# A change to a kernel

A Trainium2 kernel in raw Bass. Each change is traced through the code before it is run; then its result is given, and at the end why.

## The inputs

From the reference program:

~~~python
D_MODEL = 1024
BATCH = 1
SEQ = 2048
DEPTH = 1
D_LRU = D_MODEL // 2
D_CM = D_MODEL - D_LRU
D_MIX = D_LRU + D_CM
LRU_HEADS = 8
LRU_HEAD_DIM = D_LRU // LRU_HEADS
CM_GROUPS = 8
CONV_SHORT = 4
CONV_LONG = 31
LRU_C = 8.0
D_FF = ((8 * D_MODEL + 3 * 256 - 1) // (3 * 256)) * 256
D_IN = 2 * D_LRU + 2 * D_CM
EPS = 1e-6
kernel_name = "hymba_style_rglru_conformer_hybrid"
_drawn_inputs = setup_inputs
def setup_inputs(seed: int = 0) -> dict:
    key = jax.random.key(seed)
    ks = jax.random.split(key, 24)
    f32 = jnp.float32
    def nrm(k, shape, fan_in, scale=1.0):
        return jax.random.normal(k, shape, f32) * (scale * fan_in ** -0.5)
    def gain(k, shape):
        return 1.0 + 0.05 * jax.random.normal(k, shape, f32)
    def bias(k, shape):
        return 0.02 * jax.random.normal(k, shape, f32)
    u = jax.random.uniform(ks[9], (DEPTH, D_LRU), f32, 0.9, 0.999)
    a0 = u ** (1.0 / LRU_C)
    lru_lambda = jnp.log(a0) - jnp.log1p(-a0)
    return {
        "x": jax.random.normal(ks[0], (BATCH, SEQ, D_MODEL), f32),
        "norm_mix": gain(ks[1], (DEPTH, D_MODEL)),
        "w_in": nrm(ks[2], (DEPTH, D_MODEL, D_IN), D_MODEL),
        "conv4_w": nrm(ks[3], (DEPTH, CONV_SHORT, D_LRU), CONV_SHORT),
        "conv4_b": bias(ks[4], (DEPTH, D_LRU)),
        "gate_a_w": nrm(ks[5], (DEPTH, LRU_HEADS, LRU_HEAD_DIM, LRU_HEAD_DIM), LRU_HEAD_DIM),
        "gate_a_b": bias(ks[6], (DEPTH, D_LRU)),
        "gate_x_w": nrm(ks[7], (DEPTH, LRU_HEADS, LRU_HEAD_DIM, LRU_HEAD_DIM), LRU_HEAD_DIM),
        "gate_x_b": bias(ks[8], (DEPTH, D_LRU)),
        "lru_lambda": lru_lambda,
        "dw31_w": nrm(ks[10], (DEPTH, CONV_LONG, D_CM), CONV_LONG),
        "dw31_b": bias(ks[11], (DEPTH, D_CM)),
        "cm_ln_g": gain(ks[12], (DEPTH, D_CM)),
        "cm_ln_b": bias(ks[13], (DEPTH, D_CM)),
        "out_norm_lru": gain(ks[14], (DEPTH, D_LRU)),
        "out_norm_cm": gain(ks[15], (DEPTH, D_CM)),
        "w_out": nrm(ks[16], (DEPTH, D_MIX, D_MODEL), D_MIX, 0.5),
        "norm_ffn": gain(ks[17], (DEPTH, D_MODEL)),
        "w_gate": nrm(ks[18], (DEPTH, D_MODEL, D_FF), D_MODEL),
        "w_up": nrm(ks[19], (DEPTH, D_MODEL, D_FF), D_MODEL),
        "w_down": nrm(ks[20], (DEPTH, D_FF, D_MODEL), D_FF, 0.5),
        "norm_final": gain(ks[21], (D_MODEL,)),
    }
def setup_inputs(seed=0):
    import zlib
    import numpy as np
    out = dict(_drawn_inputs(seed))
    spreads = {}
    factors = {'gate_a_b': 8.0,
     'gate_x_b': 8.0,
     'dw31_b': 4.316,
     'cm_ln_g': 2.988,
     'cm_ln_b': 8.0,
     'out_norm_lru': 4.092,
     'out_norm_cm': 3.473,
     'norm_ffn': 3.088}
    for name, (base, spread) in spreads.items():
        noise = np.random.default_rng([zlib.crc32(name.encode()), seed]).standard_normal(out[name].shape)
        drawn = base * np.exp(spread * noise) if base else spread * noise
        out[name] = __import__('jax').numpy.asarray(drawn.astype(out[name].dtype))
    for name, factor in factors.items():
        out[name] = (out[name] * factor).astype(out[name].dtype)
    return out
~~~

## The kernel

This version passes the check below. Parts that the changes do not touch are left out, as marked.

~~~python
from contextlib import ExitStack
import concourse.bass as bass
from concourse import mybir
ALU = mybir.AluOpType
ACT = mybir.ActivationFunctionType
F32 = mybir.dt.float32
F32R = mybir.dt.float32r
BF16 = mybir.dt.bfloat16
P = 128
TILE = 512
KIB = 1024
EPS = 1e-6
LRU_C = 8.0
SCRATCH = 1024
def hybrid_block(nc, x, norm_mix, w_in, conv4_w, conv4_b, gate_a_w, gate_a_b, gate_x_w, gate_x_b,
                 lru_lambda, dw31_w, dw31_b, cm_ln_g, cm_ln_b, out_norm_lru, out_norm_cm,
                 w_out, norm_ffn, w_gate, w_up, w_down, norm_final, out):
    S, D = x.shape[1], x.shape[2]
    CH = conv4_b.shape[1]
    NJ = CH // P
    KD = D // P
    F = w_gate.shape[2]
    TAPS4, TAPS31 = conv4_w.shape[1], dw31_w.shape[1]
    HALF = 2 * TILE
    NH = S // HALF
    NS = HALF // TILE
    NT = S // P
    TPH = HALF // P
    UNITS = NH * NJ
    PPAIRS = 2 * UNITS
# ... lines 31 to 33 left out
    PAD4, PAD31 = TAPS4 - 1, TAPS31 - 1
    assert D == 2 * CH == 1024 and F % (2 * P) == 0 and S == NH * HALF and NH == 2
# ... lines 36 to 42 left out
    R_DW, R_DWB = 0, TAPS31
    R_C4 = R_DWB + 1
# ... lines 45 to 49 left out
    hhi_scr = nc.dram_tensor("hhi_scr", [P, KD, HALF], F32).ap()
    hlo_scr = nc.dram_tensor("hlo_scr", [P, KD, HALF], F32).ap()
    x2_scr = nc.dram_tensor("x2_scr", [TPH, P, D], F32).ap()
    with ExitStack() as ctx:
        base = (nc.sbuf_base + 63) // 64 * 64
        def at(name, shape, dt, offset):
            return nc.alloc_sbuf_tensor_at(name, shape, dt, offset=base + offset)
        def sem(name):
            return ctx.enter_context(nc.semaphore(name))
        h_hi = at("h_hi", [P, KD, HALF], F32R, 0)
        h_lo = at("h_lo", [P, KD, HALF], F32R, 32 * KIB)
# ... lines 61 to 66 left out
        f_hi = [at(f"f_hi{b}", [P, HALF], F32R, (48 + 4 * b) * KIB) for b in range(2)]
        f_lo = [at(f"f_lo{b}", [P, HALF], F32R, (56 + 4 * b) * KIB) for b in range(2)]
        w_hi = [at(f"w_hi{s}", [P, 2, KD, P], F32R, (64 + 16 * s) * KIB) for s in range(2)]
        w_lo = [at(f"w_lo{s}", [P, 2, KD, P], F32R, (72 + 16 * s) * KIB) for s in range(2)]
        gel = [at(f"gel{s}", [P, HALF], F32, (96 + 4 * s) * KIB) for s in range(2)]
        cv = [at(f"cv{s}", [P, HALF], F32, (104 + 4 * s) * KIB) for s in range(2)]
        c_hi = at("c_hi", [P, HALF], F32R, 112 * KIB)
        c_lo = at("c_lo", [P, HALF], F32R, 116 * KIB)
        gw_hi = at("gw_hi", [P, NJ, 2, P], F32R, 120 * KIB)
        gw_lo = at("gw_lo", [P, NJ, 2, P], F32R, 124 * KIB)
        h2_hi = at("h2_hi", [P, KD, HALF], F32R, 64 * KIB)
        h2_lo = at("h2_lo", [P, KD, HALF], F32R, 96 * KIB)
        w_raw = [at(f"w_raw{s}", [P, 2, KD, P], F32, (128 + 8 * s) * KIB) for s in range(2)]
        t_hi = [at(f"t_hi{s}", [P, KD, P], F32R, (128 + 8 * s) * KIB) for s in range(2)]
        t_lo = [at(f"t_lo{s}", [P, KD, P], F32R, (132 + 8 * s) * KIB) for s in range(2)]
        uw = at("uw", [P, HALF], F32, 144 * KIB)
        su = at("su", [P, HALF], F32, 148 * KIB)
        ib = at("ib", [P, HALF], F32, 152 * KIB)
        sg = at("sg", [P, HALF], F32, 156 * KIB)
        dst = [at(f"dst{s}", [P, HALF], F32, (160 + 4 * s) * KIB) for s in range(2)]
        y_raw = [at(f"y_raw{n}", [P, KD, P], F32, o * KIB) for n, o in enumerate((90, 112, 144, 148))]
        y_hi = [at(f"y_hi{n}", [P, KD, P], F32R, o * KIB) for n, o in enumerate((104, 120, 152, 160))]
        y_lo = [at(f"y_lo{n}", [P, KD, P], F32R, o * KIB) for n, o in enumerate((96, 124, 156, 164))]
        wd_raw = at("wd_raw", [P, 2, D], F32, 144 * KIB)
# ... lines 91 to 97 stand in the diff
        nd = [at(f"nd{m}", [P, NJ, TILE], F32, o * KIB) for m, o in enumerate((168, 64, 144, 64))]
        nrs = [at(f"nrs{m}", [P, TILE], F32, o * KIB) for m, o in enumerate((176, 88, 94, 88))]
        ny = [at(f"ny{m}", [P, NJ, TILE], F32, o * KIB) for m, o in enumerate((200, 72, 152, 72))]
        nsq = [at(f"nsq{m}", [P, NJ, TILE], F32, o * KIB) for m, o in enumerate((208, 80, 160, 80))]
        g_row = at("g_row", [P, D], F32, 200 * KIB)
        gfin = at("gfin", [P, D], F32, 204 * KIB)
        hn = [at(f"hn{s}", [P, D], F32, (208 + 4 * s) * KIB) for s in range(2)]
        junk = at("junk", [P, D], BF16, 216 * KIB)
        o = 218 * KIB
        def small(name, n, dt=F32):
            nonlocal o
            t = at(name, [P, n], dt, o)
            o += (4 * n + 31) // 32 * 32
            return t
        ident = small("ident", P)
        mean_w = small("mean_w", P)
        par = small("par", NJ * NR)
        rate = small("rate", NJ)
        rate2 = small("rate2", NJ)
        sp = [small(f"sp{n}", NJ) for n in range(4)]
        ssq = small("ssq", NT)
        rstd = small("rstd", NT)
        rms = small("rms", 2 * NT)
        xh = small("xh", NJ * PAD4)
        gh = small("gh", NJ * PAD31)
        hl = small("hl", NJ)
        eps = small("eps", 1)
        one = small("one", 1)
        two = small("two", 1)
        assert base + o <= nc.sbuf_usable_end, (base, o)
        par_rows = hn[0]
        def col(j, r):
            return par[:, j * NR + r:j * NR + r + 1]
        ps = [ctx.enter_context(nc.psum_tensor(f"ps{b}", [P, TILE], F32)) for b in range(4)]
        acc = ctx.enter_context(nc.psum_tensor("acc", [P, HALF], F32))
        ps += [acc[:, 0:TILE], acc[:, TILE:HALF]]
        ps += [ctx.enter_context(nc.psum_tensor(f"ps{b}", [P, TILE], F32)) for b in (6, 7)]
        ps = [b[:, :] for b in ps]
        f32 = lambda ap: ap.bitcast(F32)
        s_par = sem("par_loaded")
        s_gw = sem("gate_weights_loaded")
        s_gmix = sem("g_row_loaded")
        s_gfin = sem("gfin_loaded")
        s_init = sem("pool_constants")
        s_part = sem("par_transposed")
        s_parc = sem("par_copied")
        s_rate = sem("rate_ready")
        s_dve = sem("dve_step")
        s_act = sem("act_step")
        s_gws = sem("gate_weights_split")
        s_x = [sem(f"x_loaded{s}") for s in range(3)]
        s_std = sem("std_ready")
        s_xn = sem("x_normed")
        s_hhi = sem("h_hi_ready")
        s_hlo = sem("h_lo_ready")
        s_aux_done = [sem(f"aux_done{b}") for b in range(2)]
        s_rr = sem("r_ready")
        s_w = [sem(f"w_loaded{s}") for s in range(2)]
        s_whi = sem("w_hi_ready")
        s_wlo = sem("w_lo_ready")
        s_pair = [sem(f"pair_done{b}") for b in range(4)]
        s_free = [sem(f"pair_free{b}") for b in range(4)]
        s_tap0 = sem("tap0_done")
        s_conv4 = sem("conv4_done")
        s_chi = sem("c_hi_ready")
        s_clo = sem("c_lo_ready")
# ... lines 164 to 170 stand in the diff
        s_root = sem("root_ready")
        s_a = sem("a_ready")
        s_ir = sem("i_ready")
        s_ic = sem("ic_done")
        s_sic = sem("sqrt_times_ic")
        s_h = sem("scan_done")
        s_hl = sem("last_state_kept")
        s_fin = sem("unit_final")
        s_dst = [sem(f"d_stored{s}") for s in range(2)]
        s_yst = [sem(f"y_stored{s}") for s in range(2)]
        s_nld = [sem(f"norm_loaded{m}") for m in range(S // TILE)]
        s_fold = sem("chunks_summed")
        s_mean = sem("mean_done")
        s_dc = sem("centred")
        s_sq = sem("squares_ready")
        s_var = sem("var_done")
        s_nstd = sem("ln_std")
# ... lines 188 to 202 left out
        s_xr = [sem(f"residual_loaded{n}") for n in range(4)]
        s_tr = [sem(f"turned{b}") for b in range(2)]
        s_std2 = sem("std2_ready")
        s_hn = sem("hn_ready")
        s_h2hi = sem("h2_hi_ready")
        s_h2lo = sem("h2_lo_ready")
        s_h2st = [sem(f"h2_stored{n}") for n in range(2)]
        s_x2st = [sem(f"x2_stored{n}") for n in range(2)]
        s_wd = sem("w_down_loaded")
        s_wdhi = sem("wd_hi_ready")
        s_wdlo = sem("wd_lo_ready")
        s_fhi = sem("f_hi_ready")
        s_flo = sem("f_lo_ready")
        s_h2ld = [sem(f"h2_reloaded{st}") for st in range(NS)]
        s_x2ld = sem("x2_reloaded")
        s_fstd = sem("final_std")
        s_o = sem("out_row_ready")
# ... lines 220 to 231 stand in the diff
        X_NORM_AT = (7, 8, 9, 10, 12, 13, 14, 15)
        X_LO_AT = (9, 10, 11, 12, 14, 15, 16, 17)
        CONV4_AT_LAST, SCAN_AT_LAST = 9, 11
        NORM_STEP = {2: 2, 3: 5}
        TURN_FIRST = {(1, 0, 0): 0, (1, 0, 4): 1, (1, 1, 0): 2, (1, 1, 4): 3}
        TURN_REST = {(0, 0, 1): 4, (0, 0, 5): 5, (0, 1, 1): 6, (0, 1, 5): 7}
        GATES_REST = (0, 0, 5)
        NORM_BETWEEN = (0, 1, 2)
        TURN_LAST = {(0, 0, 0): NT - 2, (0, 0, 7): NT - 1}
        def aux_x(g):
            return g if g < TPH else g + NS * (NJ - 1)
        def aux_g(u, st):
            return (TPH if u < NJ - 1 else NT) + NS * u + st
        FOLDS = [(0, "mean"), (0, "lru"), (0, "var"), (1, "var"), (1, "cm")]
        FOLDS += [(2, "mean"), (2, "var"), (2, "lru"), (3, "mean"), (2, "cm"), (3, "var"), (3, "lru"), (3, "cm")]
        def folded(m, what):
            return 2 * (FOLDS.index((m, what)) + 1)
        def yb(w):
            return w % 2 + 2 * (w // TPH)
        AUX_USES = NT + NS * UNITS
# ... lines 252 to 255 left out
        def w_out_gain(k):
            return col(k % NJ, R_ONL if k < NJ else R_ONC)
        block = ctx.enter_context(nc.Block())
        @block.sync
        def _(sp_):
            def load_pair_from(q, a, b):
                sp_.dma_start(w_raw[q % 2][:, 0], a).then_inc(s_w[q % 2], 16)
                sp_.dma_start(w_raw[q % 2][:, 1], b).then_inc(s_w[q % 2], 16)
            def load_pair(q):
                u, which = divmod(q, 2)
                j = u % NJ
                if q >= 2:
                    sp_.wait_ge(s_wlo, q - 1)
                c0 = 2 * CH * (1 - which) + j * P
                load_pair_from(q, w_in_r[:, :, c0:c0 + P], w_in_r[:, :, c0 + CH:c0 + CH + P])
            def load_x(g):
                if g >= 3:
                    sp_.wait_ge(s_aux_done[1], aux_x(g - 3) + 1)
# ... lines 274 to 280 stand in the diff
                sp_.wait_ge(s_fin, u + 1)
                sp_.dma_start(y_scr[j, :, h * HALF:(h + 1) * HALF], gel[u % 2][:, :]).then_inc(s_yst[u % 2], 16)
            load_x(0)
            sp_.dma_start(g_row[:, :], norm_mix.broadcast_to([P, D])).then_inc(s_gmix, 16)
            load_x(1)
            load_x(2)
            load_pair(0)
            rows = [(dw31_w[0], R_DW, TAPS31), (dw31_b, R_DWB, 1), (conv4_w[0], R_C4, TAPS4), (conv4_b, R_C4B, 1),
                    (gate_a_b, R_BA, 1), (gate_x_b, R_BX, 1), (lru_lambda, R_LAM, 1), (cm_ln_g, R_LNG, 1),
                    (cm_ln_b, R_LNB, 1), (out_norm_lru, R_ONL, 1), (out_norm_cm, R_ONC, 1)]
            for src, r, n in rows:
                sp_.dma_start(par_rows[r:r + n, 0:CH], src).then_inc(s_par, 16)
            sp_.wait_ge(s_init, 1)
            for g, w in enumerate((gate_a_w, gate_x_w)):
                for b in range(P // HD):
                    sp_.dma_start(gw_raw[b * HD:(b + 1) * HD, :, g, b * HD:(b + 1) * HD],
                                  w[0].rearrange("(j b) i o -> b i j o", b=P // HD)[b]).then_inc(s_gw, 16)
# ... lines 298 to 319 left out
            def load_raw(q):
                if q < PPAIRS:
                    load_pair(q)
                elif q < PPAIRS + WOQ:
# ... lines 324 to 346 left out
            for u in range(UNITS):
# ... lines 348 to 352 left out
                elif u == UNITS - 1:
# ... lines 354 to 378 left out
            sp_.dma_start(g_row[:, :], norm_ffn.broadcast_to([P, D])).then_inc(s_gmix, 16)
            sp_.dma_start(gfin[:, :], norm_final.rearrange("(a d) -> a d", a=1).broadcast_to([P, D])
# ... lines 381 to 383 left out
            store_d(UNITS - 1)
            store_y(UNITS - 1)
            load_residual(3)
            units_stored(UNITS)
# ... lines 388 to 432 left out
                        cols = slice(st * TILE, (st + 1) * TILE)
                        sp_.wait_ge(s_pair[2 * st + 1], PPAIRS + 2 * FI * (h + 1))
                        sp_.dma_start(f32(h2_hi[:, :, cols]), hhi_scr[:, :, cols]).then_inc(s_h2ld[st], 16)
                        sp_.dma_start(f32(h2_lo[:, :, cols]), hlo_scr[:, :, cols]).then_inc(s_h2ld[st], 16)
                for i in range(TPH):
                    n = h * TPH + i
                    sp_.wait_ge(s_o, n + 1)
                    sp_.dma_start(outr[HALVES[h] * TPH + i], hn[n % 2][:, :]).then_inc(s_ost[n % 2], 16)
                    if h + 1 < NH:
                        sp_.dma_start(x2[:, i], x2_scr[i]).then_inc(s_x2ld, 16)
            for n in range(2):
                sp_.wait_ge(s_ost[n], 16 * NT // 2)
        @block.gpsimd
        def _(pool):
            g = nc.gpsimd
            g.memset(gw_raw[:, :, :, :], 0.0).then_inc(s_init, 1)
            g.memset(ident[:, :], 0.0).then_inc(s_init, 1)
            g.memset(mean_w[:, :], 1.0 / CH).then_inc(s_init, 1)
            g.memset(eps[:, :], EPS).then_inc(s_init, 1)
            g.memset(one[:, :], 1.0).then_inc(s_init, 1)
            g.memset(two[:, :], 2.0).then_inc(s_init, 1)
            g.memset(xl[:, 0:PAD4], 0.0).then_inc(s_init, 1)
            g.memset(glu[0][:, 0:PAD31], 0.0).then_inc(s_init, 1)
            g.memset(glu[1][:, 0:PAD31], 0.0).then_inc(s_init, 1)
            pool.wait_ge(s_init, 9)
            g.affine_select(out=ident[:, :], in_=ident[:, :], compare_op=ALU.not_equal, fill=1.0, base=0,
                            pattern=[[-1, P]], channel_multiplier=1).then_inc(s_init, 1)
            def split_lo(q):
                pool.wait_ge(s_whi, q + 1)
                g.tensor_tensor(w_lo[q % 2][:, :, :, :], w_raw[q % 2][:, :, :, :], f32(w_hi[q % 2][:, :, :, :]),
                                ALU.subtract).then_inc(s_wlo, 1)
            def output(u):
                pool.wait_ge(s_h, u + 1)
                g.tensor_tensor(gel[u % 2][:, :], gel[u % 2][:, :], cv[u % 2][:, :], ALU.mult).then_inc(s_fin, 1)
            split_lo(0)
            split_lo(1)
            def gated(u):
                h, j = divmod(u, NJ)
                s = u % 2
                for st in range(NS):
                    t = glu[s][:, PAD31 + st * TILE:PAD31 + (st + 1) * TILE]
                    pool.wait_ge(s_free[2 * st], 2 * u + 1)
                    pool.wait_ge(s_free[2 * st + 1], 2 * u + 1)
                    g.tensor_tensor(t, t, sg[:, st * TILE:(st + 1) * TILE], ALU.mult).then_inc(s_glu, 1)
                halo = gh[:, j * PAD31:(j + 1) * PAD31]
                if h == 0:
                    pool.wait_ge(s_glu, (NS + 1) * u + NS)
                    g.tensor_copy(halo, glu[s][:, HALF:HALF + PAD31]).then_inc(s_glu, 1)
                else:
                    pool.wait_ge(s_conv31, u - 1)
                    g.tensor_copy(glu[s][:, 0:PAD31], halo).then_inc(s_glu, 1)
            def gated_input(u):
                pool.wait_ge(s_ir, NS * (u + 1))
                pool.wait_ge(s_clo, u + 1)
# ... lines 487 to 506 stand in the diff
                pool.wait_ge(*{"mean": (s_nld[m], 32), "lru": (s_sqy, m + 1), "var": (s_sq, m + 1),
                               "cm": (s_sq2, m + 1)}[what])
                g.tensor_tensor(into[:, 0:2], source[:, 0:2], source[:, 2:4], ALU.add).then_inc(s_fold, 1)
                pool.wait_ge(s_fold, folded(m, what) - 1)
                g.tensor_tensor(into[:, 0], into[:, 0], into[:, 1], ALU.add).then_inc(s_fold, 1)
            gated(0)
            for u in range(UNITS):
                if u == N0:
                    fold(0, "mean")
# ... lines 516 to 523 stand in the diff
                    gated_input(u - 1)
                    decay(u - 1)
                    scan_input(u - 1)
                if 2 * u + 3 < PPAIRS:
                    split_lo(2 * u + 3)
                pool.wait_ge(s_chi, u + 1)
                g.tensor_tensor(c_lo[:, :], cv[u % 2][:, :], f32(c_hi[:, :]), ALU.subtract).then_inc(s_clo, 1)
                if u >= 1:
                    output(u - 1)
                if u + 1 < UNITS:
                    gated(u + 1)
            def y_lo_part(w):
                pool.wait_ge(s_yhi, w + 1)
                g.tensor_tensor(y_lo[yb(w)][:, :, :], y_raw[yb(w)][:, :, :], f32(y_hi[yb(w)][:, :, :]),
                                ALU.subtract).then_inc(s_ylo, 1)
            gated_input(UNITS - 1)
            pool.wait_ge(s_yst[0], 16 * UNITS // 2)
            y_lo_part(0)
            decay(UNITS - 1)
            y_lo_part(1)
# ... lines 544 to 550 stand in the diff
                y_lo_part(w)
                for m, first in NORM_STEP.items():
                    if w == {2: 3, 3: 5}[m]:
                        fold(m, "mean")
                    if w - first == 2:
                        fold(m, "var")
                        fold(m, "lru")
                    if w - first == 4:
                        fold(m, "cm")
            Q0 = PPAIRS + WOQ
            def split_down(count):
                pool.wait_ge(s_wdhi, count)
                g.tensor_tensor(wd_lo[:, :, :], wd_raw[:, :, :], f32(wd_hi[:, :, :]), ALU.subtract).then_inc(s_wdlo, 1)
            def split_ffn(b, count):
                pool.wait_ge(s_whi, count)
                g.tensor_tensor(wf_lo[b][:, :, :, :], w_raw[b][:, :, :, :], f32(wf_hi[b][:, :, :, :]),
                                ALU.subtract).then_inc(s_wlo, 1)
# ... lines 568 to 575 left out
        def _(act):
            a = nc.scalar
            steps = [0]
            def step(ins):
                steps[0] += 1
                ins.then_inc(s_act, 1)
                act.wait_ge(s_act, steps[0])
# ... lines 583 to 601 left out
            def copy_d(u):
# ... lines 603 to 605 left out
                a.copy(dst[u % 2][:, :], acc[:, :]).then_inc(s_dcopy, 1)
# ... lines 607 to 621 left out
            def norm_swish(m):
                act.wait_ge(s_dn, m + 1)
                for j in range(NJ):
                    a.activation(nd[m][:, j], nd[m][:, j], ACT.Silu, scale=col(j, R_LNG), bias=col(j, R_LNB)
# ... lines 626 to 643 left out
                        tap0(u)
                act.wait_ge(s_pair[2 * st + 1], done)
                if first:
                    if u >= 1:
                        act.wait_ge(s_glu, (NS + 1) * (u - 1) + st + 1)
                    a.activation(sg[:, cols], ps[2 * st + 1], ACT.Sigmoid).then_inc(s_free[2 * st + 1], 1)
                else:
                    if st == 0 and u >= 2:
                        act.wait_ge(s_yst[s], 16 * (u // 2))
                    a.activation(gel[s][:, cols], ps[2 * st + 1], ACT.Gelu_apprx_tanh).then_inc(s_free[2 * st + 1], 1)
            def tap0(u):
                h, j = divmod(u, NJ)
                halo = xh[:, j * PAD4:(j + 1) * PAD4]
                act.wait_ge(s_free[2], 2 * u + 2)
                if h == 0:
                    step(a.copy(halo, xl[:, HALF:HALF + PAD4]))
                else:
                    step(a.copy(xl[:, 0:PAD4], halo))
                if u >= 2:
                    act.wait_ge(s_fin, u - 1)
                a.activation(cv[u % 2][:, :], xl[:, 0:HALF], ACT.Identity, scale=col(j, R_C4), bias=col(j, R_C4B)
                             ).then_inc(s_tap0, 1)
            def gates(u):
                j = u % NJ
                for st in range(NS):
                    cols = slice(st * TILE, (st + 1) * TILE)
                    act.wait_ge(s_aux_done[0], aux_g(u, st) + 1)
                    if st == 0 and u >= 1:
                        act.wait_ge(s_h, u)
                    a.activation(uw[:, cols], ps[6], ACT.Sigmoid, bias=col(j, R_BA)).then_inc(s_rr, 1)
                    act.wait_ge(s_aux_done[1], aux_g(u, st) + 1)
                    if st == 0 and u >= 1:
                        act.wait_ge(s_ic, u)
                    a.activation(ib[:, cols], ps[7], ACT.Sigmoid, bias=col(j, R_BX)).then_inc(s_ir, 1)
            def gate_functions(u):
                j = u % NJ
                act.wait_ge(s_rr, NS * (u + 1))
                if u == 0:
                    act.wait_ge(s_rate, 3)
                a.activation(su[:, :], uw[:, :], ACT.Tanh, scale=rate[:, j:j + 1]).then_inc(s_te, 1)
                a.activation(uw[:, :], uw[:, :], ACT.Exp, scale=rate2[:, j:j + 1]).then_inc(s_te, 1)
            def root(u):
                act.wait_ge(s_q, 2 * (u + 1))
                a.activation(su[:, :], su[:, :], ACT.Sqrt, scale=-1.0).then_inc(s_root, 1)
                a.activation(uw[:, :], uw[:, :], ACT.Identity, scale=-1.0, bias=1.0).then_inc(s_a, 1)
            def c_split(u):
                act.wait_ge(s_conv4, u + 1)
                if u >= 1:
                    act.wait_ge(s_aux_done[1], aux_g(u - 1, NS - 1) + 1)
                a.copy(c_hi[:, :], cv[u % 2][:, :]).then_inc(s_chi, 1)
            act.wait_ge(s_init, 10)
            for g in range(3):
                x_std(g)
            x_hi(0)
            split_hi(0)
            x_hi(1)
            for g in range(3, TPH):
                x_std(g)
                x_hi(g - 1)
            x_hi(TPH - 1)
            act.wait_ge(s_parc, 2)
            a.activation(sp[1][:, :], sp[0][:, :], ACT.Exp).then_inc(s_rate, 1)
            split_hi(1)
            act.wait_ge(s_gw, 16 * 4)
            a.copy(gw_hi[:, :, :, :], gw_raw[:, :, :, :]).then_inc(s_gws, 1)
            for u in range(UNITS):
                evacuate(u, 0, True)
                evacuate(u, 1, True)
                if 2 * u + 2 < PPAIRS:
                    split_hi(2 * u + 2)
                if u >= NJ:
# ... lines 715 to 717 left out
                elif u >= 1:
# ... lines 719 to 758 left out
            def w_out_hi(n):
# ... lines 760 to 763 left out
                for e in range(2):
                    ins = a.activation(wo_hi[:, 2 * n + e], w_raw[q % 2][:, e].rearrange("p k c -> p (k c)"),
                                       ACT.Copy, scale=w_out_gain(2 * n + e))
                ins.then_inc(s_whi, 1)
# ... lines 768 to 774 left out
            gates(UNITS - 1)
            act.wait_ge(s_fin, UNITS - 1)
            y_split(0)
            gate_functions(UNITS - 1)
# ... lines 779 to 783 left out
            root(UNITS - 1)
# ... lines 785 to 787 left out
            copy_d(UNITS - 1)
# ... lines 789 to 799 left out
            def h2_hi(w):
# ... lines 801 to 803 left out
                elif 2 <= w < TPH:
                    act.wait_ge(s_h2st[w % 2], 32 * (w // 2))
                elif w == TPH:
# ... lines 807 to 872 left out
        def _(dve):
            v = nc.vector
            steps = [0]
            def step(ins):
                steps[0] += 1
                ins.then_inc(s_dve, 1)
                dve.wait_ge(s_dve, steps[0])
            def x_norm(g):
# ... lines 881 to 884 left out
                v.scalar_tensor_tensor(out=xt[g % 3][:, :], in0=xt[g % 3][:, :], scalar=rstd[:, g:g + 1],
                                       in1=g_row[:, :], op0=ALU.mult, op1=ALU.mult).then_inc(s_xn, 1)
            def x_lo(g):
                i = g % TPH
                for b in range(2):
                    dve.wait_ge(s_hhi, 2 * g + b + 1)
                    cols = slice(i * P, (i + 1) * P)
                    v.tensor_tensor(h_lo[:, 4 * b:4 * b + 4, cols], ps[6 + b].rearrange("p (k s) -> p k s", k=4),
                                    f32(h_hi[:, 4 * b:4 * b + 4, cols]), ALU.subtract).then_inc(s_hlo, 1)
            def parameters():
# ... lines 895 to 898 left out
                step(v.tensor_scalar(sp[1][:, :], lam, -1.0, None, ALU.mult))
                v.tensor_tensor(sp[0][:, :], lam, sp[1][:, :], ALU.min).then_inc(s_parc, 1)
            def decay_rate():
# ... lines 902 to 904 left out
                step(v.tensor_scalar(z[:, :], e[:, :], 2.0, None, ALU.add))
                step(v.reciprocal(z[:, :], z[:, :]))
                step(v.tensor_tensor(z[:, :], z[:, :], e[:, :], ALU.mult))
                step(v.tensor_tensor(z2[:, :], z[:, :], z[:, :], ALU.mult))
                top = 10
                step(v.tensor_scalar(poly[:, :], z2[:, :], 1.0 / (2 * top + 1), 1.0 / (2 * top - 1), ALU.mult, ALU.add))
                for n in range(top - 2, -1, -1):
                    step(v.tensor_tensor(poly[:, :], poly[:, :], z2[:, :], ALU.mult))
                    step(v.tensor_scalar(poly[:, :], poly[:, :], 1.0 / (2 * n + 1), None, ALU.add))
                step(v.tensor_tensor(poly[:, :], poly[:, :], z[:, :], ALU.mult))
                step(v.tensor_scalar(z2[:, :], lam, -1.0, 0.0, ALU.mult, ALU.max))
                step(v.scalar_tensor_tensor(out=poly[:, :], in0=poly[:, :], scalar=2.0, in1=z2[:, :],
                                            op0=ALU.mult, op1=ALU.add))
                v.tensor_scalar(rate[:, :], poly[:, :], LRU_C / 2, None, ALU.mult).then_inc(s_rate, 1)
                v.tensor_scalar(rate2[:, :], poly[:, :], -LRU_C, None, ALU.mult).then_inc(s_rate, 1)
            def gate_weights_lo():
                dve.wait_ge(s_gws, 1)
                v.tensor_tensor(gw_lo[:, :, :, :], gw_raw[:, :, :, :], f32(gw_hi[:, :, :, :]), ALU.subtract
# ... lines 923 to 934 left out
            def norm_centre(m, bank):
                dve.wait_ge(s_mean, m + 1)
                v.tensor_tensor(nd[m][:, :, :], nd[m][:, :, :], ps[bank][:, None, :].broadcast_to([P, NJ, TILE]),
                                ALU.subtract).then_inc(s_dc, 1)
            def norm_scale(m):
# ... lines 940 to 942 left out
                v.tensor_tensor(nd[m][:, :, :], nd[m][:, :, :], nrs[m][:, None, :].broadcast_to([P, NJ, TILE]),
                                ALU.mult).then_inc(s_dn, 1)
# ... lines 945 to 948 left out
            def conv4(u):
                s, j = u % 2, u % NJ
                dve.wait_ge(s_tap0, u + 1)
                for k in range(1, TAPS4):
                    ins = v.scalar_tensor_tensor(out=cv[s][:, :], in0=xl[:, k:k + HALF], scalar=col(j, R_C4 + k),
                                                 in1=cv[s][:, :], op0=ALU.mult, op1=ALU.add)
                    if k == TAPS4 - 1:
                        ins.then_inc(s_conv4, 1)
                    else:
                        step(ins)
            def scan(u):
                h, j = divmod(u, NJ)
                s = u % 2
                dve.wait_ge(s_sic, u + 1)
                dve.wait_ge(s_a, u + 1)
                if u == NJ:
                    dve.wait_ge(s_hl, NJ)
                v.tensor_tensor_scan(cv[s][:, :], uw[:, :], su[:, :], 0.0 if h == 0 else hl[:, j:j + 1],
                                     ALU.mult, ALU.add).then_inc(s_h, 1)
                if h == 0:
                    dve.wait_ge(s_h, u + 1)
                    v.tensor_copy(hl[:, j:j + 1], cv[s][:, HALF - 1:HALF]).then_inc(s_hl, 1)
            def w_out_lo(n):
                q = PPAIRS + n
                dve.wait_ge(s_whi, q + 1)
                for e in range(2):
                    k = 2 * n + e
                    ins = v.scalar_tensor_tensor(out=wo_lo[:, k], in0=w_raw[q % 2][:, e].rearrange("p k c -> p (k c)"),
                                                 scalar=w_out_gain(k), in1=f32(wo_hi[:, k]),
                                                 op0=ALU.mult, op1=ALU.subtract)
                ins.then_inc(s_wlo, 1)
            def add_row(w):
                if w == 4:
                    norm_rms(1)
                if w % 4 == 0:
                    dve.wait_ge(s_rms, w // 4 + 1)
                dve.wait_ge(s_xr[w % 4], 16 * (w // 4 + 1))
                row = x2[:, w % TPH]
                for group in range(2):
                    for dh in range(2):
                        e = 2 * group + dh
                        cols = slice(dh * TILE, (dh + 1) * TILE)
                        dve.wait_ge(s_out[e], w + 1)
                        if group:
                            dve.wait_ge(s_outf[dh], w + 1)
                        v.scalar_tensor_tensor(out=row[:, cols], in0=ps[e],
                                               scalar=rms[:, 2 * w + group:2 * w + group + 1],
                                               in1=row[:, cols], op0=ALU.mult, op1=ALU.add).then_inc(s_outf[e], 1)
# ... lines 997 to 1004 stand in the diff
                                x_norm(TPH + g)
                            if place == X_LO_AT[g]:
                                x_lo(TPH + g)
                    if place == {NJ - 1: CONV4_AT_X, UNITS - 1: CONV4_AT_LAST}.get(u, CONV4_AT):
# ... lines 1009 to 1015 stand in the diff
                        add_row(0)
                    if u == UNITS - 1 and place == CENTRE_AT_LAST:
                        norm_centre(1, 6)
                    if u == UNITS - 1 and place in W_OUT_AT:
                        w_out_lo(W_OUT_AT.index(place))
# ... lines 1021 to 1047 stand in the diff
            def h2_lo(w):
                i = w % TPH
                hi, lo, cols = turned(w)
                for b in range(2):
                    dve.wait_ge(s_h2hi, 2 * w + b + 1)
                    v.tensor_tensor(lo[:, 4 * b:4 * b + 4, cols], ps[6 + b].rearrange("p (k s) -> p k s", k=4),
                                    f32(hi[:, 4 * b:4 * b + 4, cols]), ALU.subtract).then_inc(s_h2lo, 1)
            for w in range(NT):
                i, g = w % TPH, w
                if w:
                    add_row(w)
                if w == 0:
                    norm_scale(1)
                if w >= 1:
                    h2_lo(w - 1)
                dve.wait_ge(s_std2, w + 1)
                step(v.reciprocal(rstd[:, w:w + 1], rstd[:, w:w + 1]))
# ... lines 1065 to 1069 left out
                v.scalar_tensor_tensor(out=hn[w % 2][:, :], in0=x2[:, i], scalar=rstd[:, w:w + 1], in1=g_row[:, :],
                                       op0=ALU.mult, op1=ALU.mult).then_inc(s_hn, 1)
# ... lines 1072 to 1079 left out
            def hidden(h, i):
                for b in range(2):
                    pairs = PPAIRS + 2 * FI * h + b + 1
                    for st in range(NS):
# ... lines 1084 to 1087 left out
                        v.tensor_tensor(act_gate[n][:, :], act_gate[n][:, :], ps[2 * st + 1], ALU.mult
                                        ).then_inc(s_free[2 * st + 1], 1)
                        dve.wait_ge(s_fhi, done + 4 * i)
                        v.tensor_tensor(f_lo[b][:, st * TILE:(st + 1) * TILE], act_gate[n][:, :],
                                        f32(f_hi[b][:, st * TILE:(st + 1) * TILE]), ALU.subtract
                                        ).then_inc(s_flo, 1)
            def down_sum(h, i, e):
# ... lines 1095 to 1102 left out
                v.tensor_tensor(x2[:, t, dh * TILE:(dh + 1) * TILE], x2[:, t, dh * TILE:(dh + 1) * TILE],
                                ps[4 + bank], ALU.add).then_inc(s_outf[bank], 1)
            def final_row(h, t):
# ... lines 1106 to 1112 left out
                v.scalar_tensor_tensor(out=hn[n % 2][:, :], in0=x2[:, t], scalar=rstd[:, t:t + 1], in1=gfin[:, :],
                                       op0=ALU.mult, op1=ALU.mult).then_inc(s_o, 1)
# ... lines 1115 to 1125 left out
        def _(pe):
            def product(bank, lhs, rhs, chunks, start=True, stop=True, before=None):
                for n, c in enumerate(chunks):
                    if before:
                        before(c)
                    first, last = start and n == 0, stop and n == len(chunks) - 1
                    pe.matmul(bank, lhs[0](c), rhs[0](c), start=first, stop=False)
                    pe.matmul(bank, lhs[0](c), rhs[1](c), start=False, stop=False)
                    mm = pe.matmul(bank, lhs[1](c), rhs[0](c), start=False, stop=last)
# ... lines 1135 to 1155 left out
            def free_aux(b, use):
                turned = sum(aux_x(g) < use for g in range(NT))
                gates = sum(aux_g(u, st) < use for u in range(UNITS) for st in range(NS))
# ... lines 1159 to 1170 left out
            def norm_rows(m, what, bank, done):
                tile, chunks = summed(m, what)
                for j in range(chunks):
                    mm = pe.matmul(ps[bank], mean_w[:, :], tile[:, j], start=j == 0, stop=j == chunks - 1)
                mm.then_inc(done, 1)
            def norm_columns(m, what, bank, done):
                tile, chunks = summed(m, what)
                for t in range(TILE // P):
                    for j in range(chunks):
                        mm = pe.matmul(ps[bank][:, t:t + 1], tile[:, j, t * P:(t + 1) * P], mean_w[:, 0:1],
                                       start=j == 0, stop=j == chunks - 1)
                mm.then_inc(done, 1)
            def norm_mean(m, bank):
                norm_rows(m, "mean", bank, s_mean)
            def norm_var(m, bank):
                norm_rows(m, "var", bank, s_var)
            def norm_sums_lru(m, bank):
                norm_columns(m, "lru", bank, s_rm2)
            def norm_sums_cm(m, bank):
                norm_columns(m, "cm", bank, s_rm1)
            pe.wait_ge(s_init, 10)
            turn_x(0)
            pe.wait_ge(s_par, 16 * 11)
            for j in range(NJ):
                mm = pe.transpose(ps[3][:, j * NR:(j + 1) * NR], par_rows[0:NR, j * P:(j + 1) * P], ident[0:NR, 0:NR])
            mm.then_inc(s_part, 1)
            for g in range(1, TPH // 2):
                turn_x(g)
            def project(q):
                h, r = divmod(q, 2 * NJ)
                pe.wait_ge(s_wlo, q + 1)
                def tiles(st):
                    pe.wait_ge(s_hlo, 2 * (h * TPH + (st + 1) * TILE // P))
                    if q == 0 and st == 1:
                        pe.wait_ge(s_parc, 1)
                def turn(st, e, k):
                    if q % 2 == 1 and q > 1 and (st, e, k) == GATES_REST:
                        gates_tile(q // 2 - 1, 1)
                    if q in (2 * N0 + 2, 2 * N0 + 4) and (st, e, k) == NORM_BETWEEN:
                        pe.wait_ge(s_rr, NS * (q // 2 - 1))
                        pe.wait_ge(s_ir, NS * (q // 2 - 1))
# ... lines 1212 to 1240 left out
            for u in range(UNITS):
# ... lines 1242 to 1246 left out
            pe.wait_ge(s_rr, NS * (UNITS - 1))
            norm_sums_cm(0, 6)
            gates_ready(UNITS - 1)
            for st in range(NS):
                gates_tile(UNITS - 1, st)
# ... lines 1252 to 1266 left out
            def norm_steps(w):
                if w == NORM_STEP[2] + 1:
                    pe.wait_ge(s_dcopy, UNITS)
                    norm_sums_cm(1, 5)
                for m, first in NORM_STEP.items():
                    if w - first == 1:
                        pe.wait_ge(*((s_dcopy, UNITS) if m == 2 else (s_dc, 3)))
# ... lines 1274 to 1366 left out
~~~

## The check

Each version is built for the chip and then run in the instruction-level simulator with its race detector on. The run must end, and the outputs must be finite and agree with the reference within bounds. A version can fail by a data race, a semaphore race, a deadlock, NaN or inf, wrong values, a read of memory that it has not written, or a refusal by the build. The simulator fills memory that was never written with NaN and refuses most reads of bytes that still belong to an earlier tile.

## Change 1, to the kernel above

~~~diff
--- before.py
+++ after.py
@@ -91,7 +91,6 @@
         act_gate = [at(f"act_gate{n}", [P, TILE], F32, (152 + 2 * n) * KIB) for n in range(4)]
         xt = [at(f"xt{s}", [P, D], F32, (168 + 4 * s) * KIB) for s in range(3)]
         gw_raw = at("gw_raw", [P, NJ, 2, P], F32, 180 * KIB)
-        acc2 = at("acc2", [P, HALF], F32, 180 * KIB)
         xl = at("xl", [P, HALF + 32], F32, 184 * KIB)
         glu = [at(f"glu{s}", [P, HALF + 32], F32, 184 * KIB + 4224 * (1 + s)) for s in range(2)]
         x2 = at("x2", [P, TPH, D], F32, 168 * KIB)
@@ -164,7 +163,6 @@
         s_glu = sem("glu_done")
         s_conv31 = sem("conv31_done")
         s_dcopy = sem("d_copied")
-        s_dadd = sem("d_complete")
         s_te = sem("tanh_and_exp_ready")
         s_p = sem("one_minus_a_ready")
         s_q = sem("a2_minus_one_ready")
@@ -220,12 +218,7 @@
         s_ost = [sem(f"out_stored{n}") for n in range(2)]
         HALVES = (1, 0)
         N0 = NJ + 1
-        LEAD = 3
-        even, odd = list(range(0, TAPS31, 2)), list(range(1, TAPS31, 2))
-        TAP_ORDER = even[:LEAD]
-        for n in range(len(odd)):
-            TAP_ORDER += [odd[n]] + even[LEAD + n:LEAD + n + 1]
-        CONV4_AT, SCAN_AT, CENTRE_AT, LATE_AT = 19, 21, 16, 27
+        CONV4_AT, CENTRE_AT, LATE_AT = 19, 16, 27
         W_OUT_AT = (12, 14, 17, 19)
         CENTRE_AT_LAST, ROW0_AT = 16, 24
         CONV4_AT_X = 18
@@ -274,7 +267,7 @@
                 sp_.dma_start(xt[g % 3][:, :], xr[g]).then_inc(s_x[g % 3], 16)
             def store_d(u):
                 h, j = divmod(u, NJ)
-                sp_.wait_ge(s_dadd, u + 1)
+                sp_.wait_ge(s_dcopy, u + 1)
                 sp_.dma_start(d_scr[j, :, h * HALF:(h + 1) * HALF], dst[u % 2][:, :]).then_inc(s_dst[u % 2], 16)
             def store_y(u):
                 h, j = divmod(u, NJ)
@@ -487,20 +480,17 @@
                 g.tensor_tensor(cv[u % 2][:, :], cv[u % 2][:, :], ib[:, :], ALU.mult).then_inc(s_ic, 1)
             def decay(u):
                 pool.wait_ge(s_te, 2 * (u + 1))
-                g.tensor_tensor(uw[:, :], uw[:, :], one[:, 0:1].broadcast_to([P, HALF]), ALU.add).then_inc(s_p, 1)
+                g.tensor_scalar(uw[:, :], uw[:, :], 1.0, None, ALU.add).then_inc(s_p, 1)
                 pool.wait_ge(s_p, 2 * u + 1)
                 g.tensor_tensor(uw[:, :], uw[:, :], su[:, :], ALU.mult).then_inc(s_p, 1)
                 pool.wait_ge(s_p, 2 * u + 2)
-                g.tensor_tensor(su[:, :], uw[:, :], two[:, 0:1].broadcast_to([P, HALF]), ALU.subtract).then_inc(s_q, 1)
+                g.tensor_scalar(su[:, :], uw[:, :], -2.0, None, ALU.add).then_inc(s_q, 1)
                 pool.wait_ge(s_q, 2 * u + 1)
                 g.tensor_tensor(su[:, :], su[:, :], uw[:, :], ALU.mult).then_inc(s_q, 1)
             def scan_input(u):
                 pool.wait_ge(s_root, u + 1)
                 pool.wait_ge(s_ic, u + 1)
                 g.tensor_tensor(su[:, :], su[:, :], cv[u % 2][:, :], ALU.mult).then_inc(s_sic, 1)
-            def complete_d(u):
-                pool.wait_ge(s_dcopy, u + 1)
-                g.tensor_tensor(dst[u % 2][:, :], dst[u % 2][:, :], acc2[:, :], ALU.add).then_inc(s_dadd, 1)
             def fold(m, what):
                 into = ny[m] if what == "lru" else nsq[m]
                 source = nd[m] if what == "mean" else into
@@ -516,8 +506,6 @@
                 if u == N0 + 1:
                     fold(0, "lru")
                     fold(0, "var")
-                if u >= 1:
-                    complete_d(u - 1)
                 if 2 * u + 2 < PPAIRS:
                     split_lo(2 * u + 2)
                 if u >= 1:
@@ -544,7 +532,6 @@
             scan_input(UNITS - 1)
             fold(1, "var")
             y_lo_part(2)
-            complete_d(UNITS - 1)
             output(UNITS - 1)
             fold(1, "cm")
             for w in range(3, NT):
@@ -997,8 +984,9 @@
             def conv31(u):
                 j = u % NJ
                 t = glu[u % 2]
-                last = [0, 0]
-                for place, k in enumerate(TAP_ORDER):
+                last = 0
+                for k in range(TAPS31):
+                    place = k
                     if u == NJ - 1:
                         for g in range(TPH):
                             if place == X_NORM_AT[g]:
@@ -1009,7 +997,7 @@
                         conv4(u)
                     if place == CENTRE_AT and u == N0:
                         norm_centre(0, 6)
-                    if u >= 1 and place == (SCAN_AT_LAST if u == UNITS - 1 else SCAN_AT):
+                    if u == UNITS - 1 and place == SCAN_AT_LAST:
                         scan(u - 1)
                     if u == UNITS - 1 and place == ROW0_AT:
                         norm_rms(0)
@@ -1021,27 +1009,23 @@
                     if place == LATE_AT:
                         if u == N0 + 1:
                             norm_scale(0)
-                    e = k % 2
-                    sum_ = (acc, acc2)[e]
                     if k == 0:
                         dve.wait_ge(s_glu, (NS + 1) * (u + 1))
                         if u >= 1:
                             dve.wait_ge(s_dcopy, u)
-                        ins = v.tensor_scalar(sum_[:, :], t[:, 0:HALF], col(j, R_DW), col(j, R_DWB), ALU.mult, ALU.add)
-                    elif k == 1:
-                        if u >= 1:
-                            dve.wait_ge(s_dadd, u)
-                        ins = v.tensor_scalar(sum_[:, :], t[:, 1:1 + HALF], col(j, R_DW + 1), None, ALU.mult)
+                        ins = v.tensor_scalar(acc[:, :], t[:, 0:HALF], col(j, R_DW), col(j, R_DWB), ALU.mult, ALU.add)
                     else:
-                        dve.wait_ge(s_dve, steps[0] if place == TAPS31 - 1 else last[e])
-                        ins = v.scalar_tensor_tensor(out=sum_[:, :], in0=t[:, k:k + HALF], scalar=col(j, R_DW + k),
-                                                     in1=sum_[:, :], op0=ALU.mult, op1=ALU.add)
-                    if place == TAPS31 - 1:
+                        dve.wait_ge(s_dve, last)
+                        ins = v.scalar_tensor_tensor(out=acc[:, :], in0=t[:, k:k + HALF], scalar=col(j, R_DW + k),
+                                                     in1=acc[:, :], op0=ALU.mult, op1=ALU.add)
+                    if k == TAPS31 - 1:
                         ins.then_inc(s_conv31, 1)
                     else:
                         steps[0] += 1
-                        last[e] = steps[0]
+                        last = steps[0]
                         ins.then_inc(s_dve, 1)
+                if u >= 1 and u < UNITS - 1:
+                    scan(u - 1)
             for u in range(UNITS):
                 conv31(u)
             scan(UNITS - 1)
~~~

### Trace

1. The diff, hunk by hunk.
 - It drops the buffer `acc2` (180 KiB, 4 KiB) and the semaphore `s_dadd`.
 - It drops `TAP_ORDER`, `LEAD` and `SCAN_AT`.
 - `store_d` waits on `s_dcopy` instead of `s_dadd`.
 - On Pool, two `tensor_tensor` with broadcast `one`/`two` in `decay` become `tensor_scalar` with 1.0 and -2.0.
 - `complete_d`, its loop call and its tail call are removed.
 - `conv31` runs taps 0..30 in order into `acc` (banks 4 and 5) with a scalar `last`.
 - `scan(u - 1)` moves from place 21 to the end of `conv31(u)` for 1 <= u < 7. At u = 7 it stays at place 11.

2. Constants. CH = 512, NJ = 4, NH = 2, NS = 2, UNITS = 8, N0 = 5. `two`, `one` and their memsets stay, so `pool.wait_ge(s_init, 9)` still counts nine memsets and the `affine_select` makes ten. The waits for 10 on ACT and PE are met.

3. `decay` arithmetic. It was uw + 1 and uw - 2; it is now uw + 1.0 and uw + (-2.0). Both give the same fp32 result. Operands are SBUF fp32, with no PSUM on Pool, and the immediates are fp32. The first writes `uw` in place and increments `s_p` to 2u+1. The next line waits 2u+1, then 2u+2, and `s_q` reaches 2u+1 and 2u+2 as before. Is `tensor_scalar` legal on Pool? The Trainium skill does not say so outright; it describes Pool as able to do ordinary elementwise work, merely slower with two inputs. Nothing printed forbids it; a small doubt stays.

4. Tap chain, u = 0. k = 0: wait `s_glu` 3, `tensor_scalar` writes acc, `s_dve` incremented, `last` = steps[0]. k = 1: wait `s_dve` >= last, so tap 0 has completed before acc is read. The Trainium skill's vector engine page says the DRAIN does not protect a same-engine read after write, and this wait does. At k = 19 `conv4(u)` runs between taps. It adds two steps, each waited on; `last` still names tap 18, whose count is lower, so the wait is passed legitimately. At k = 30 `last` names tap 29 and the instruction increments `s_conv31` only.

5. Does `s_conv31` still cover everything? The old last place waited for `steps[0]` because two sums were open. Now one chain exists, each tap waiting for its predecessor. Nothing calls `step` between tap 29 and tap 30 (places used: at most 27). The sum is therefore complete when the increment fires.

6. Bias and values. Tap 0 includes `R_DWB`; every k from 1 to 30 adds its product once. The highest read is t[30:1054] of 1056 columns. Thirty-one fp32 additions in another order move only the last bits. Each tap after tap 0 has one PSUM input (`acc`) and one SBUF tensor, which respects the one-PSUM-input rule.

7. acc between units. `copy_d(u-1)` on ACT reads acc and increments `s_dcopy` to u; tap 0 of unit u waits `s_dcopy` u. Odd taps used to be held by `s_dadd`; they now follow tap 0 through `s_dve`. PE uses bank 5 only after `pe.wait_ge(s_dcopy, UNITS)` in the printed part. No collision on banks 4 and 5 appears.

8. dst. Its sole writer is now `a.copy(dst[u % 2]...)`, attached to `s_dcopy`. `store_d` waits u+1, exactly the writer's completion. Reuse at u+2 must wait for `s_dst`; that line is among 603 to 605, left out. `copy_d` was already the first overwriter of the slot before the change, so the requirement has not moved.

9. Pool waits lost with `complete_d(u-1)`: `s_dcopy` >= u. Which later Pool write leaned on it? `gated(u+1)` writes glu[(u+1)%2], last read by `conv31(u-1)`. The halo write at h = 1 has its own `pool.wait_ge(s_conv31, u - 1)` with the argument u+1, so it waits for u. The body multiplies in place what the evacuation wrote, after `s_free[2 * st]`; that evacuation had to wait for the old reader itself, earlier than this point (lines left out).

10. Tail aliases. `nsq[2]` covers 160 to 168 KiB, which is both dst slots. `fold(2, "mean")` writes it after `s_nld[2]` >= 32. Those loads fetch `d_scr` for all four j of the second half, unit 7 included, so the stores from dst must be finished; `units_stored(UNITS)` follows `store_d(UNITS - 1)`. x2 row 3 is 168 + 12 = 180 KiB, the old acc2. `load_residual(3)` follows `store_d(7)`, now behind `s_dcopy` 8. The last earlier users there are the reads of gw_raw by ACT and DVE, early in both in-order queues, ahead of `copy_d(7)` and `conv31(7)`.

11. Scan coverage. End of `conv31(1)` runs scan(0), ..., end of `conv31(6)` runs scan(5), place 11 of `conv31(7)` runs scan(6), and the tail runs scan(7). Each runs once and in order, and `s_h` counts 1..8. scan(4) waits `s_hl` 4, produced by scans 0 to 3.

12. Can the later scan deadlock? At u = 3: tap 0 needs `s_glu` 12, from gated(3) in Pool iteration 2, after output(1), which needs scan(1) at the end of `conv31(2)`. This is available. conv4(3) needs tap0(3), which waits `s_fin` 2, i.e. output(1); also available. scan(2) needs `s_sic` 3 from Pool iteration 3, whose part up to `scan_input(2)` does not await the end of `conv31(3)` in any printed line.

13. What lies between place 21 and the end? Besides the taps, only `norm_scale(0)` at u = 6, place 27, now ahead of scan(5). Does its input need `s_h` 6? PE's q = 14 step waits `s_rr` and `s_ir` for 2*6 = 12, i.e. gates(5), which wait `s_h` 5 = scan(4), already done. gates(6) is the first waiter for `s_h` 6. Its ps[6] tile would overwrite the variance bank, so the ACT reader of that bank should come first if the variance uses bank 6. The exact ACT line is left out; the printed data flow shows no cycle.

14. Overwrites against the later scan. tap0(u+1) writes cv[(u-1)%2] after `s_fin` u, which follows scan(u-1). gates(u) writes `uw` after `s_h` u. gate functions write `su` after all `s_rr` of that unit, also past `s_h` u. The later read stays guarded.

15. Weighing. The change undoes a split accumulation consistently. The riskiest point is scan(5) behind `norm_scale(0)`, closed on printed lines by the q = 14 wait needing only gates(5); next comes `tensor_scalar` on Pool. No fault was met, so the forecast is a pass.

Verdict before the run: it passes the check (chance of passing: 90 in 100).

### Result

The version failed with a data race.

~~~text
RaceCondition: Single-core race (core 0)
WRITE(cv0_69) without proper synchronization with prior op READ(cv0_69) which is DVE instruction #134, but this WRITE is only synchronized with DVE instructions through #133.
Prior Instruction I-2284 : DVE TensorCopy wait:S[scan_done]>=1 out=[dt.float32@hl_149_set:[[4, 128], [1, 1]]] in=[dt.float32@cv0_69_set+1023:[[1024, 128], [1, 1]]]  update:S[last_state_kept]++1
Current Instruction I-1157 : ACT Activation wait:S[unit_final]>=1 out=[dt.float32@cv0_69_set:[[1024, 128], [1, 1024]]] in=[dt.float32@xl_110_set:[[1056, 128], [1, 1024]], dt.float32@par_137_set+124:[[176, 128], [1, 1]], dt.float32@par_137_set+120:[[176, 128], [1, 1]], 0] func=ActivationFunctionType.Identity  update:S[tap0_done]++1
~~~

## Trying a fix

The message names the ACT `Identity` of `tap0(2)`, which overwrites `cv[0]` after waiting `s_fin` >= 1. That count proves `output(0)` and the scan behind `s_h` 1. It does not prove DVE #134, the copy of column 1023 into `hl`, which follows that scan and increments `s_hl`; DVE is known only through #133. Moving `scan(u - 1)` behind the last tap set this off: at place 21 the copy preceded the `s_conv31` increment, which likely reached ACT through `copy_d`. A repair has to order each first-half copy before `tap0` two units later. `tap0` is the overwriter, so a wait there for `s_hl` >= min(u - 1, NJ) serves units 2 to 5 precisely, and `scan` can stay at the end. The other printed overwrites of scan operands follow `s_h`.

~~~diff
--- before.py
+++ after.py
@@ -649,4 +649,5 @@
                 if u >= 2:
                     act.wait_ge(s_fin, u - 1)
+                    act.wait_ge(s_hl, min(u - 1, NJ))
                 a.activation(cv[u % 2][:, :], xl[:, 0:HALF], ACT.Identity, scale=col(j, R_C4), bias=col(j, R_C4B)
                              ).then_inc(s_tap0, 1)
~~~

`s_hl` reaches u - 1 when the copy of unit u - 2 ends, and stays at 4 after the first half. The copy follows directly on a scan that `s_fin` already requires, so the wait adds no cycle and no memory. The remaining risk is hidden by the early stop: at u = 6 `norm_scale(0)` now precedes `scan(5)`, and its ACT supplier is left out. If that supplier follows `tap0(7)`, a deadlock appears. A pass is still the likelier result. Chance of passing: 79 in 100.

The patched version passed the check.

The run confirms that the wait closes the race and that the feared deadlock does not arise; the patched version was not run on a chip. The patch cures the fault. It gives up only the chance for `tap0` to start before the copy ends, and the later scan stays. Pool's `output` could have carried the wait instead. The path through `copy_d` was a guess at left-out lines, marked likely.

## Why change 1 failed

Engines run independently and only semaphores order them, as the Trainium skill's architecture overview states.

On a chip nothing orders the pair either, but the copy needs only one column and ACT waits behind a 1024-column Pool multiply. Whether `hl` would ever be wrong is unclear; not run.

The trace in hindsight. Step 14 went wrong: "tap0(u+1) writes cv[(u-1)%2] after `s_fin` u, which follows scan(u-1)." It took the scan as the last DVE access to cv. Step 11 even used the trailing copy for `s_hl` 4, yet only as a producer of hl. In the failing version the printed waits on `s_hl` are DVE's own. Comparing the moved call with `ins.then_inc(s_conv31, 1)` would have shown that this signal no longer comes after the copy.

Step 15 then named the riskiest point as scan(5) behind `norm_scale(0)` and stated that no fault was met. The counts in steps 4 and 12 hold. Step 13 is wrong, without effect on the result, that gates(6) is the first waiter for `s_h` 6: Pool's `output(5)` waits for it in iteration 6, and `tap0(7)` waits behind that through `s_fin` 6. The only fold for tile 0's variance, `fold(0, "var")`, stands before `output(5)` in that iteration, and the patched version ran to its end, so no cycle arises there. Step 3's doubt about `tensor_scalar` on Pool did not materialise: the patched version passed with it.

To carry over. When a call is moved past an instruction whose semaphore other engines wait on, list every access inside the call, trailing copies included, and find for each the wait that orders it against the next conflicting access of those bytes on another engine: the next writer after a read, the next reader or writer after a write. A wait on the main instruction's signal does not cover a later reader in the same function.
